# A change to a kernel

A Trainium2 kernel in raw Bass for eight cores. Each change is traced through the code before it is run; then its result is given, and at the end why.

## The inputs

From the reference program:

~~~python
D_MODEL = 2048
BATCH = 2
SEQ = 4096
DEPTH = 1
N_HEADS_MOBA = 8
HEAD_DIM_MOBA = 128
MOBA_BLOCK = 256
MOBA_TOPK = 3
MOBA_Q_CHUNK = 32
N_HEADS_RET = 8
HEAD_DIM_RET_QK = 128
HEAD_DIM_RET_V = 256
RET_CHUNK = 128
ROPE_BASE = 10000.0
N_GROUPS = 4
EXPERTS_PER_GROUP = 8
N_EXPERTS = N_GROUPS * EXPERTS_PER_GROUP
EXPERT_TOPK = 2
D_EXPERT = 512
RMS_EPS = 1e-6
GN_EPS = 1e-6
NEG_BIG = -1e30
W_MOBA = N_HEADS_MOBA * HEAD_DIM_MOBA
W_RET_QK = N_HEADS_RET * HEAD_DIM_RET_QK
W_RET_V = N_HEADS_RET * HEAD_DIM_RET_V
IN_SIZES = (W_MOBA, W_MOBA, W_MOBA, W_RET_QK, W_RET_QK, W_RET_V, W_RET_V, D_MODEL, D_MODEL)
N_IN = sum(IN_SIZES)
kernel_name = "hybrid_moba_retention_hmoe_block"
def setup_inputs(seed: int = 0) -> dict:
    key = jax.random.key(seed)
    ks = jax.random.split(key, 16)
    f = jnp.float32
    n = jax.random.normal
    return {
        "x": n(ks[0], (BATCH, SEQ, D_MODEL), f),
        "norm_mix_w": 1.0 + 0.05 * n(ks[1], (DEPTH, D_MODEL), f),
        "w_in": n(ks[2], (DEPTH, D_MODEL, N_IN), f) * D_MODEL ** -0.5,
        "ret_gn_w": 1.0 + 0.05 * n(ks[3], (DEPTH, W_RET_V), f),
        "w_branch_moba": n(ks[4], (DEPTH, W_MOBA, D_MODEL), f) * W_MOBA ** -0.5,
        "w_branch_ret": n(ks[5], (DEPTH, W_RET_V, D_MODEL), f) * W_RET_V ** -0.5,
        "w_out": n(ks[6], (DEPTH, D_MODEL, D_MODEL), f) * D_MODEL ** -0.5,
        "norm_ffn_w": 1.0 + 0.05 * n(ks[7], (DEPTH, D_MODEL), f),
        "w_router_group": n(ks[8], (DEPTH, D_MODEL, N_GROUPS), f) * D_MODEL ** -0.5,
        "b_router_group": 0.01 * n(ks[9], (DEPTH, N_GROUPS), f),
        "w_router_expert": n(ks[10], (DEPTH, N_GROUPS, D_MODEL, EXPERTS_PER_GROUP), f) * D_MODEL ** -0.5,
        "b_router_expert": 0.01 * n(ks[11], (DEPTH, N_GROUPS, EXPERTS_PER_GROUP), f),
        "w_expert_gate": n(ks[12], (DEPTH, N_EXPERTS, D_MODEL, D_EXPERT), f) * D_MODEL ** -0.5,
        "w_expert_up": n(ks[13], (DEPTH, N_EXPERTS, D_MODEL, D_EXPERT), f) * D_MODEL ** -0.5,
        "w_expert_down": n(ks[14], (DEPTH, N_EXPERTS, D_EXPERT, D_MODEL), f) * D_EXPERT ** -0.5,
        "norm_final_w": 1.0 + 0.05 * n(ks[15], (D_MODEL,), f),
    }
~~~

## The kernel

This version passes the check below. Parts that the changes do not touch are left out, as marked.

~~~python
from contextlib import ExitStack
import numpy as np
import ml_dtypes
import concourse.bass as bass
import concourse.mybir as mybir
from concourse.bass_utils import run_bass_kernel_spmd
F32 = mybir.dt.float32
BF16 = mybir.dt.bfloat16
I32 = mybir.dt.int32
AF = mybir.ActivationFunctionType
ALU = mybir.AluOpType
D = 2048
NSLOT = 4096
NOWN = 1024
OWN0 = NSLOT - NOWN
NH = 8
NEXP = 32
DEXP = 512
SCALE = 128.0 ** -0.5
NEG = -30000.0
RMS_EPS = 1e-6
GN_EPS = 1e-6
NOV = 7
NWB = 8
NWE = 5
NBLK = 2 * NEXP + 2 * NOV
NCST = 76 + NBLK + NOV + 1 + 128 + 12
DECL = []
UNIQ = [0]
class Buf:
    __slots__ = ("name", "w", "r", "excl")
    def __init__(self, name, excl=False):
        self.name = name
        self.w = None
        self.r = {}
        self.excl = excl
class Sched:
    ENG = ("pe", "dve", "act", "pool", "sp")
    def __init__(self, nc):
        self.nc = nc
        self.eng = {"pe": nc.tensor, "dve": nc.vector, "act": nc.scalar,
                    "pool": nc.gpsimd, "sp": nc.sync}
        self.sem = {e: nc.alloc_semaphore("s_" + e) for e in self.ENG}
        self.cnt = {e: 0 for e in self.ENG}
        self.waited = {}
        self.dsem = {}
        self.dcnt = {}
        self.ninst = 0
    def _wait(self, x, tok):
        if tok is None:
            return
        if tok[0] == "dma":
            _, slot, val = tok
            key = (x, "dma", slot)
            if self.waited.get(key, 0) >= val:
                return
            self.eng[x].wait_ge(self.dsem[slot], val)
            self.waited[key] = val
        else:
            e, val = tok
            if e == x and x == "pe":
                return
            key = (x, e)
            if self.waited.get(key, 0) >= val:
                return
            self.eng[x].wait_ge(self.sem[e], val)
            self.waited[key] = val
    def _deps(self, x, reads, writes):
        for b in reads:
            self._wait(x, b.w)
            if b.excl:
                for t in b.r.values():
                    if t[0] != x:
                        self._wait(x, t)
        for b in writes:
            self._wait(x, b.w)
            for t in b.r.values():
                self._wait(x, t)
    @staticmethod
    def _commit(tok, reads, writes):
        k = tok[:-1]
        for b in reads:
            b.r[k] = tok
        for b in writes:
            b.w = tok
            b.r = {}
    def op(self, x, fn, reads=(), writes=()):
        self._deps(x, reads, writes)
        ins = fn(self.eng[x])
        self.cnt[x] += 1
        ins.then_inc(self.sem[x], 1)
        tok = (x, self.cnt[x])
        self._commit(tok, reads, writes)
        self.ninst += 1
        return tok
    def dma(self, q, slot, out, in_, reads=(), writes=()):
        if slot not in self.dsem:
            self.dsem[slot] = self.nc.alloc_semaphore("d_" + slot)
            self.dcnt[slot] = 0
        self._deps(q, reads, writes)
        ins = self.eng[q].dma_start(out=out, in_=in_)
        self.dcnt[slot] += 16
        ins.then_inc(self.dsem[slot], 16)
        tok = ("dma", slot, self.dcnt[slot])
        self._commit(tok, reads, writes)
        self.ninst += 1
        return tok
    def barrier(self):
        for x in self.ENG:
            for e in self.ENG:
                if self.cnt[e] > 0:
                    self._wait(x, (e, self.cnt[e]))
            for slot, v in self.dcnt.items():
                self._wait(x, ("dma", slot, v))
def build(upto="full", debug=False, nheads=NH):
    nc = bass.Bass("TRN2", target_bir_lowering=False)
    S = Sched(nc)
    DECL.clear()
    early = upto in ("p0", "p1")
    def din(name, shape, dt=F32):
        DECL.append(name)
        return nc.dram_tensor(name, list(shape), dt, kind="ExternalInput")
# ... lines 123 to 134 left out
    dmask_d = din("dmask", [128, 256], BF16).ap()
    if not early:
        wbm = din("wbm", [1024, D]).ap()
        wbr = din("wbr", [D, D]).ap()
        wout = din("wout", [D, D]).ap()
        wr36_d = din("wr36", [D, 36]).ap()
        br36_d = din("br36", [1, 36])
        weg = din("weg", [NEXP, D, DEXP]).ap()
        weu = din("weu", [NEXP, D, DEXP]).ap()
        wed = din("wed", [NEXP, DEXP, D]).ap()
        nw2_d = din("nw2", [1, D])
        cst_d = din("cst", [128, NCST]).ap()
        cstb_d = din("cstb", [128, 256], BF16).ap()
        out = nc.dram_tensor("out", [NOWN, D], F32, kind="ExternalOutput").ap()
    hT_scr = nc.dram_tensor("hT_scr", [8 * 128, 8192], BF16).ap()
    oy_scr = nc.dram_tensor("oy_scr", [3072, NOWN], BF16).ap()
    h_scr = nc.dram_tensor("h_scr", [OWN0, D], BF16).ap()
    b_hs = [Buf(f"hs{t}") for t in range(24)]
    b_scr = [Buf(f"scr{g}") for g in range(8)]
    b_oy = Buf("oy")
    if not early:
        MATS = (weg.rearrange("e (g p t) n -> e p g (t n)", p=128, t=2), weu.rearrange("e (g p t) n -> e p g (t n)", p=128, t=2),
                wed.rearrange("e (q p) n -> e p q n", p=128))
    dbg = {}
    pb = [nc.alloc_psum_tensor(f"pb{i}", [128, 512], F32) for i in range(8)]
    b_pb = [Buf(f"pb{i}", excl=True) for i in range(8)]
    def pbf(i):
        return pb[i][:, :].bitcast(BF16)
    def sb(name, shape, dt=F32):
        return nc.alloc_sbuf_tensor("s_" + name, list(shape), dt)
    ident = sb("ident", [128, 128], BF16); b_ident = Buf("ident")
    S.dma("sp", "c0_1", ident[:, :], ident_d[:, :], writes=[b_ident])
    def rms_tile(src_ap, b_src, junk, b_junk, st, b_st, j):
        S.op("act", lambda e: e.activation(out=junk[:, :], in_=src_ap, func=AF.Square,
                                           accum_out=st[:, 2 * j:2 * j + 1]),
             reads=[b_src], writes=[b_junk, b_st])
        S.op("act", lambda e: e.activation(out=st[:, 2 * j:2 * j + 1], in_=st[:, 2 * j:2 * j + 1],
                                           func=AF.Sqrt, scale=1.0 / D, bias=RMS_EPS),
             reads=[b_st], writes=[b_st])
        S.op("dve", lambda e: e.reciprocal(out=st[:, 2 * j + 1:2 * j + 2], in_=st[:, 2 * j:2 * j + 1]),
             reads=[b_st], writes=[b_st])
    tp_cnt = [0]
    def transpose_tile(hb, b_hb, dst_fn, b_dst_fn, banks=(0, 1, 2, 3, 4, 5, 6, 7)):
        for cq in range(4):
            bk = banks[tp_cnt[0] % len(banks)]
# ... lines 180 to 191 left out
    def tmp01(name, shape, dt=F32):
        UNIQ[0] += 1
        return es01.enter_context(nc.sbuf_tensor(f"t{UNIQ[0]}_" + name, list(shape), dt))
    arena = nc.alloc_sbuf_tensor("s_arena", [128, 49152], BF16)
    def aview(off, a, b):
        return arena[:, off:off + a * b].rearrange("p (a b) -> p a b", b=b)
    W1b = aview(30720, 16, 1152); b_W1 = [Buf(f"W1b{i}") for i in range(9)]
    hTg = [aview(8192 * i, 16, 512) for i in range(2)]
    PW = [aview(16384 + o_, n_, 256) for o_, n_ in ((0, 16), (4096, 16), (8192, 8), (10240, 16))]
    b_PW = [[Buf(f"PW{i}_{j}") for j in range(4)] for i in range(2)]
    PWK = [PW]
# ... lines 203 to 205 left out
    def load_w1(h):
        for col, wd, off in ((1024 + h * 128, 128, 128), (4096 + h * 128, 128, 384), (2048 + h * 128, 128, 512), (5120 + h * 256, 256, 640),
                             (h * 128, 128, 0), (3072 + h * 128, 128, 256), (7168 + h * 256, 256, 896)):
            S.dma("pool", f"wq{off}", W1b[:, :, off:off + wd], w_in[:, col:col + wd].rearrange("(c p) n -> p c n", p=128),
                  writes=b_W1[off // 128:(off + wd) // 128])
    def load_fc(fp):
        k = fp % 2
        s_ = slice(fp * 256, (fp + 1) * 256)
        for j, v in enumerate((w_in[:, 9216 + fp * 256:9216 + (fp + 1) * 256], w_in[:, 11264 + fp * 256:11264 + (fp + 1) * 256],
                               wbm[:, s_], wbr[:, s_])):
            S.dma("pool", f"fw{k}_{j}", PWK[k][j][:, :, :], v.rearrange("(c p) n -> p c n", p=128),
                  writes=[b_PW[k][j]] + (b_ring + b_tab if fp == 0 else []))
    load_w1(0)
    if True:
      with ExitStack() as es:
        def tmp(name, shape, dt=F32):
            UNIQ[0] += 1
            return es.enter_context(nc.sbuf_tensor(f"t{UNIQ[0]}_" + name, list(shape), dt))
# ... lines 224 to 227 left out
        b_c1 = Buf("c1")
        S.dma("sp", "c1_4", dT[:, :, :], dT_d[:, :, :], writes=[b_c1])
        S.dma("sp", "c1_5", cols[:, :, :], cols_d[:, :, :], writes=[b_c1])
        S.dma("sp", "c1_6", pmask[:, :, :], pmask_d[:, :, :], writes=[b_c1])
        S.dma("sp", "c1_7", selhot[:, :, :], selhot_d[:, :, :], writes=[b_c1])
        S.dma("sp", "c1_8", dmask[:, :], dmask_d[:, :], writes=[b_c1])
        S.dma("sp", "c1_9", gnwB[:, :], bass.AP(gnw_d, 0, [[0, 128], [1, D]]), writes=[b_c1])
        b_hTg = [[Buf(f"hTg{i}_{j}") for j in range(8)] for i in range(2)]
        rto = tmp("rto", [128, 2, NOWN]); b_rto = Buf("rto")
        S.dma("sp", "rto", rto[:, :, :], rot_d[:, :, :], writes=[b_rto])
        KT = tmp("KT", [128, NSLOT], BF16); b_KT = [Buf(f"KT{g}") for g in range(8)]
        V = tmp("V", [128, 32, 129], BF16); b_V = [Buf(f"V{g}") for g in range(8)]
        QT = tmp("QT", [128, NOWN], BF16); b_QT = Buf("QT")
        QRT = tmp("QRT", [128, NOWN], BF16); b_QRT = Buf("QRT")
        KRT = tmp("KRT", [128, NOWN], BF16); b_KRT = Buf("KRT")
        KZ = [tmp(f"KZ{i}", [128, 4, 128], BF16) for i in range(2)]; b_KZ = [Buf(f"KZ{i}") for i in range(2)]
# ... lines 244 to 254 left out
        PT = [N8[:, 3072:3584], N8[:, 3584:4096], tmp("PT2", [128, 512], BF16)[:, :]]; b_PT = [Buf(f"PT{i}") for i in range(3)]
# ... lines 256 to 268 left out
        AT = U16[:, 2048:4096].rearrange("p (a b) -> p a b", b=128)
# ... lines 270 to 277 left out
        hslot += [(x_[:, :, :].rearrange("p a b -> p (a b)"), bl_) for x_, bl_ in ((RVo, b_RVo), (SGo, b_SGo), (Rb, b_Rb))]
        S.op("pool", lambda e: e.memset(V[:, :, :], 1.0), writes=b_V)
        rc = [0]
        bkc = [0]
        def nb():
            bkc[0] += 1
            return bkc[0] % 4
        def rotary_evac(bk, dst_ap, b_dst, o0):
# ... lines 286 to 293 left out
            S.op("dve", lambda e: e.tensor_tensor(out=t2[r][64:128, :], in0=pb[bk][0:64, :], in1=rti[64:128, 1, :], op=ALU.mult),
                 reads=[b_pb[bk], b_rti], writes=[b_t2[r]])
            S.op("pool", lambda e: e.tensor_tensor(out=dst_ap, in0=t1[r][:, :], in1=t2[r][:, :], op=ALU.add),
                 reads=[b_t1[r], b_t2[r]], writes=[b_dst])
        def proj_fm(col, hti, b_hti):
            bk = nb()
            for c in range(16):
                S.op("pe", lambda e: e.matmul(pb[bk][:, :], lhsT=W1b[:, c, col:col + 128], rhs=hti[:, c, :],
                                              start=(c == 0), stop=(c == 15)),
                     reads=[b_W1[col // 128]] + b_hti, writes=[b_pb[bk]])
            return bk
        def retA(h):
            for n in range(8):
                cs = slice(n * 128, (n + 1) * 128)
                bk = nb()
                S.op("pe", lambda e: e.matmul(pb[bk][:, 0:128], lhsT=KRT[:, cs], rhs=QRT[:, cs], start=True, stop=True),
                     reads=[b_KRT, b_QRT], writes=[b_pb[bk]])
                S.op("dve", lambda e: e.tensor_tensor(out=STb8[:, n, :], in0=pb[bk][:, 0:128], in1=dT[:, h, :], op=ALU.mult),
                     reads=[b_pb[bk], b_c1], writes=[b_STb8[n]])
            for n in range(8):
                cs = slice(n * 128, (n + 1) * 128)
                r = n % 2
                bi_, bc_ = nb(), nb()
                S.op("pe", lambda e: e.matmul(pb[bc_][:, 0:256], lhsT=QRT[:, cs], rhs=Rb[:, n, :], start=True, stop=True),
                     reads=[b_QRT, b_Rb[n]], writes=[b_pb[bc_]])
                S.op("pe", lambda e: e.matmul(pb[bi_][:, 0:256], lhsT=STb8[:, n, :], rhs=RVo[:, n, :], start=True, stop=True),
                     reads=[b_STb8[n], b_RVo[n]], writes=[b_pb[bi_]])
                S.op("act", lambda e: e.activation(out=tcx[r][:, :], in_=pb[bc_][:, 0:256], func=AF.Copy, scale=cols[:, 0, h:h + 1]),
                     reads=[b_pb[bc_], b_c1], writes=[b_tcx[r]])
                S.op("dve", lambda e: e.tensor_tensor(out=osb8[:, n, :], in0=pb[bi_][:, 0:256], in1=tcx[r][:, :], op=ALU.add),
                     reads=[b_pb[bi_], b_tcx[r]], writes=[b_osb8[n]])
        def retB(h):
# ... lines 326 to 332 left out
            for n in range(8):
                S.op("dve", lambda e: e.tensor_scalar(out=osb8[:, n, :], in0=osb8[:, n, :], scalar1=gst8[:, n, 6:7],
                                                      scalar2=gst8[:, n, 9:10], op0=ALU.subtract, op1=ALU.mult),
                     reads=[b_osb8[n], b_gst8[n]], writes=[b_osb8[n]])
                S.op("pool", lambda e: e.tensor_tensor(out=yb8[:, n, :], in0=osb8[:, n, :], in1=SGo[:, n, :], op=ALU.mult),
                     reads=[b_osb8[n], b_SGo[n]], writes=[b_yb8[n]])
        def retC(h):
            for n in range(8):
                cs = slice(n * 128, (n + 1) * 128)
                tb = nb()
                tpv = pbf(tb)[:, 0:256].rearrange("p (a b) -> p a b", b=128)
                for k2 in range(2):
                    S.op("pe", lambda e: e.transpose(out=tpv[:, k2, :], in_=yb8[:, n, k2 * 128:(k2 + 1) * 128], identity=ident[:, :]),
                         reads=[b_yb8[n], b_ident], writes=[b_pb[tb]])
                S.op("act", lambda e: e.copy(out=YRTs[:, :, cs], in_=tpv), reads=[b_pb[tb]], writes=[b_YRTs])
            S.dma("sp", "yr", oy_scr[1024 + h * 256:1024 + (h + 1) * 256, :].rearrange("(k p) t -> p k t", p=128),
                  YRTs[:, :, :], reads=[b_YRTs], writes=[b_oy])
        def load_grp(g, gi):
            S.dma("sp", f"hl{gi}", hTg[gi].rearrange("p a b -> p (a b)"), hT_scr[g * 128:(g + 1) * 128, :],
                  reads=[b_scr[g]], writes=b_hTg[gi])
        def load_tab(h, g):
            S.dma("sp", f"tb{g % 2}", tab[g % 2].rearrange("p a b -> p (a b)"), rtab_d[h, g], writes=[b_tab[g % 2]])
        def load_htok(g):
            for tl in range(4):
                t = 4 * g + tl
                S.dma("sp", f"ht{t % 5}", ring[t % 5], h_scr[t * 128:(t + 1) * 128, :], reads=[b_hs[t]], writes=[b_ring[t % 5]])
        def hsl(h, t):
            if h > 0:
                return hslot[t % 5]
            return hslot[t % 8] if t < 24 else hslot[(t - 24) % 5]
        def p0_x(t):
            if t < 32:
                S.dma("sp", f"x{t % 2}", xst[t % 2], xs[t * 128:(t + 1) * 128, :], writes=b_xst[t % 2])
        def p0_a(t):
# ... lines 367 to 377 left out
            if t < 24:
                S.dma("sp", f"hk{t % 4}", h_scr[t * 128:(t + 1) * 128, :], hb, reads=b_hb, writes=[b_hs[t]])
            p0_x(t + 2)
        def p0_t(t):
# ... lines 382 to 397 left out
            if tl == 3:
                S.dma("pool", f"hs{gi}", hT_scr[g * 128:(g + 1) * 128, :], hTg[gi].rearrange("p a b -> p (a b)"), reads=b_hTg[gi], writes=[b_scr[g]])
        def amm(h, g):
            kz = g % 2
            for tl in range(4):
                t = 4 * g + tl
                hb, b_hb = hsl(h, t)
                for j in range(4):
                    S.op("pe", lambda e: e.matmul(pb[4 + j][:, :], lhsT=KZ[kz][:, tl, :], rhs=hb[:, 512 * j:512 * (j + 1)],
                                                  start=(t == 0), stop=(t == 23)),
                         reads=[b_KZ[kz]] + b_hb, writes=[b_pb[4 + j]])
        def past_vrk(h, g, tl, gi):
# ... lines 410 to 433 left out
            S.op("act", lambda e: e.copy(out=V[:, t - 1:t + 1, 0:128], in_=pv_[:, :, 128:256]), reads=[b_pb[bk]], writes=[b_V[g]])
            S.op("pool", lambda e: e.tensor_tensor(out=KZ[kp][:, tl - 1:tl + 1, :], in0=t1v, in1=t2v, op=ALU.add),
                 reads=[b_t1[r], b_t2[r]], writes=[b_KZ[kp]])
        def own_v(h, g, tl, gi):
# ... lines 438 to 452 left out
            S.op("act", lambda e: e.activation(out=sil[si][:, :], in_=pb[bk2][:, 0:256], func=AF.Silu), reads=[b_pb[bk2]], writes=[b_sil[si]])
            S.op("pool", lambda e: e.tensor_tensor(out=SGo[:, n, :], in0=sil[si][:, :], in1=gnwB[:, h * 256:(h + 1) * 256], op=ALU.mult),
                 reads=[b_sil[si], b_c1], writes=[b_SGo[n]])
        def a_evict():
            for j in range(4):
                if j % 2 == 0:
                    S.op("act", lambda e: e.copy(out=Abf[:, 512 * j:512 * j + 512], in_=pb[4 + j][:, :]), reads=[b_pb[4 + j]], writes=[b_osb8[j]])
                else:
                    S.op("dve", lambda e: e.tensor_copy(out=Abf[:, 512 * j:512 * j + 512], in_=pb[4 + j][:, :]), reads=[b_pb[4 + j]], writes=[b_osb8[j]])
# ... lines 462 to 474 left out
        def r_mm():
            bk = nb()
            for c in range(16):
                S.op("pe", lambda e: e.matmul(pb[bk][:, 0:256], lhsT=AT[:, c, :], rhs=W1b[:, c, 640:896], start=(c == 0), stop=(c == 15)),
                     reads=b_osb8[4 + 2 * (c // 8):6 + 2 * (c // 8)] + b_W1[5:7], writes=[b_pb[bk]])
            S.op("dve", lambda e: e.tensor_copy(out=Rst[0][:, :], in_=pb[bk][:, 0:256]), reads=[b_pb[bk]], writes=[b_R[0]])
        def kz_own(h, g):
            gi = g % 2
            tb = nb()
            tpv = pbf(tb)[:, 0:512].rearrange("p (a b) -> p a b", b=128)
            for tl in range(4):
                o_ = (g - 6) * 512 + tl * 128
                S.op("pe", lambda e: e.transpose(out=tpv[:, tl, :], in_=KRT[:, o_:o_ + 128], identity=ident[:, :]),
                     reads=[b_KRT, b_ident], writes=[b_pb[tb]])
            S.op("act", lambda e: e.activation(out=KZ[gi][:, :, :], in_=tpv, func=AF.Copy, scale=cols[:, 1, h:h + 1]),
                 reads=[b_pb[tb], b_c1], writes=[b_KZ[gi]])
        def u_mm(g):
            gi = g % 2
            for tl in range(4 if g == 6 else 3):
                n = (g - 6) * 4 + tl
                S.op("pe", lambda e: e.matmul(pb[4 + n // 2][:, 256 * (n % 2):256 * (n % 2) + 256], lhsT=KZ[gi][:, tl, :], rhs=RVo[:, n, :],
                                              start=True, stop=True),
                     reads=[b_KZ[gi], b_RVo[n]], writes=[b_pb[4 + n // 2]])
        def chain(h, n0, n1):
            for n in range(n0, n1):
                S.op("dve", lambda e: e.tensor_copy(out=Rb[:, n, :], in_=Rst[n % 2][:, :]), reads=[b_R[n % 2]], writes=[b_Rb[n]])
                if n < 7:
                    S.op("dve", lambda e: e.scalar_tensor_tensor(out=Rst[(n + 1) % 2][:, :], in0=Rst[n % 2][:, :], scalar=cols[:, 2, h:h + 1],
                                                                 in1=pb[4 + n // 2][:, 256 * (n % 2):256 * (n % 2) + 256], op0=ALU.mult, op1=ALU.add),
                         reads=[b_pb[4 + n // 2], b_c1, b_R[n % 2]], writes=[b_R[(n + 1) % 2]])
# ... lines 505 to 527 left out
        def gate2(h):
            for qt in range(8):
                qs = slice(qt * 128, (qt + 1) * 128)
                tb = nb()
                S.op("pe", lambda e: e.transpose(out=pbf(tb)[:, 0:128], in_=selbp8[:, qt, :], identity=ident[:, :]),
                     reads=[b_selbp8[qt], b_ident], writes=[b_pb[tb]])
                S.op("act", lambda e: e.copy(out=maskT[0:16, qs], in_=pbf(tb)[0:16, 0:128]), reads=[b_pb[tb]], writes=[b_maskT])
        vb = [0]
        trc = [0]
        late = []
        p0_x(0)
        p0_x(1)
        load_tab(0, 0)
        for t in range(4):
            p0_a(t)
            p0_t(t)
        for h in range(nheads):
            order = list(range(8)) if h in (0, nheads - 1) else [0, 1, 2, 6, 3, 4, 5, 7]
            ga = 7 if h < nheads - 1 else 6
            pa = None
            for pos, g in enumerate(order):
                own = g >= 6
                gi = pos % 2
                if h > 0 and 1 <= pos < 7:
                    load_grp(order[pos + 1], (pos + 1) % 2)
                if g + 1 < 6:
                    load_tab(h, g + 1)
                gs_ = slice(g * 512, (g + 1) * 512)
                o0 = (g - 6) * 512
                pre = h == 0 and g < 7
                if pre:
                    p0_a(4 * g + 4)
                bk = proj_fm(128, hTg[gi], b_hTg[gi])
                S.op("act", lambda e: e.copy(out=KT[:, gs_], in_=pb[bk][:, :]), reads=[b_pb[bk]], writes=[b_KT[g]])
                S.op("dve", lambda e: e.tensor_reduce(out=kms[:, 2 * g:2 * g + 2],
                                                      in_=pb[bk][:, :].rearrange("p (a b) -> p a b", b=256),
                                                      axis=mybir.AxisListType.X, op=ALU.add),
                     reads=[b_pb[bk]], writes=[b_kms])
                while late:
                    late.pop(0)()
                if pa is not None:
                    amm(h, pa)
                pa = None if own else g
                if g == ga:
                    a_evict()
                if h > 0 and g < 6:
                    load_htok(g)
                if h > 0 and pos in (1, 2, 3):
                    (retA, retB, retC)[pos - 1](h - 1)
                if own:
# ... lines 578 to 583 left out
                    if g == 7:
                        if h == 0:
                            S.op("pool", lambda e: e.memset(N8[:, :], 0.0), writes=[b_nw1, b_maskT, b_OATs] + b_selbp8 + b_PT[0:2])
                        gate1(h)
                    if g == ga:
# ... lines 589 to 601 left out
                        if tl == 1 and g == 7:
                            gate2(h)
                        if tl == 1 and g == 7 and ga == 7:
                            u_mm(6)
                            chain(h, 0, 4)
                        if tl == 2 and (g == 7 or ga == 6 or h == 0):
                            kz_own(h, g)
                    else:
                        past_vrk(h, g, tl, gi)
                    if pre:
                        p0_t(4 * g + 4 + tl)
            u_mm(7)
            chain(h, 4, 8)
            if h + 1 < nheads:
                load_grp(0, 0)
                load_grp(1, 1)
                load_tab(h + 1, 0)
            if h + 1 == nheads:
                retA(h)
            if h + 1 < nheads:
                load_w1(h + 1)
            else:
                if not early:
                    load_fc(0)
                retB(h)
            stbanks = (0, 1, 6)
            stc = [0]
            obanks = (2, 3, 6, 7)
            qkc = [0]
            for P in range(2):
                items = []
                for kt in range(24):
                    items.append(dict(kt=kt, q0=512 * P, w=512, mask=("sel", kt // 2),
                                      pv=[(128 * a_, obanks[a_], False) for a_ in range(4)]))
                for qb in range(2):
                    i = 2 * P + qb
                    oa_, ob_ = obanks[2 * qb], obanks[2 * qb + 1]
                    for kt in range(24, 24 + 2 * i):
                        items.append(dict(kt=kt, q0=256 * i, w=256, mask=("sel", kt // 2), pv=[(0, oa_, False), (128, ob_, False)]))
                    items.append(dict(kt=24 + 2 * i, q0=256 * i, w=256, mask=("dm",), pv=[(0, oa_, True), (128, ob_, False)]))
                    items.append(dict(kt=24 + 2 * i + 1, q0=256 * i + 128, w=128, mask=("dm",), pv=[(0, ob_, True)]))
                first = {ob: True for ob in obanks}
                def emit_qk(it):
# ... lines 645 to 662 left out
                def emit_pv(it):
                    kt, pi = it["kt"], it["pi"]
                    g_ = kt // 4
                    for pc, ob, last in it["pv"]:
                        S.op("pe", lambda e: e.matmul(pb[ob][:, 0:129], lhsT=PT[pi][:, pc:pc + 128], rhs=V[:, kt, :],
                                                      start=first[ob], stop=last),
                             reads=[b_PT[pi], b_V[g_]], writes=[b_pb[ob]])
                        first[ob] = False
# ... lines 671 to 690 left out
                def outp(P=P, h=h):
                    for a_ in range(4):
                        qt = 4 * P + a_
                        ri = a_
                        tb = 4 + trc[0] % 2
                        trc[0] += 1
                        S.op("pe", lambda e: e.transpose(out=pbf(tb)[:, 0:128], in_=OAt[ri][:, :], identity=ident[:, :]),
                             reads=[b_OAt[ri], b_ident], writes=[b_pb[tb]])
                        S.op("act", lambda e: e.copy(out=OATs[:, qt * 128:(qt + 1) * 128], in_=pbf(tb)[:, 0:128]),
                             reads=[b_pb[tb]], writes=[b_OATs])
                    if P == 1:
                        S.dma("sp", "oa", oy_scr[h * 128:(h + 1) * 128, :], OATs[:, :], reads=[b_OATs], writes=[b_oy])
                late.append(outp)
        while late:
            late.pop(0)()
        retC(nheads - 1)
        S.barrier()
    b_Wbf = [Buf(f"Wbf{i}") for i in range(NWB)]
    b_xres = [Buf(f"xres{t}") for t in range(8)]
    sig_f = AF.Sigmoid
    if True:
        bufA = nc.alloc_sbuf_tensor("s_bufA", [128, 16, NOWN], BF16)
        nc_mix = bufA
        Wob0 = nc.alloc_sbuf_tensor("s_Wbf2", [128, 8192], BF16)[:, :]
        def load_wo(cg, ap, b_):
            S.dma("pool", f"wg{WOS[cg]}", ap.rearrange("p (c n) -> p c n", n=512), wout[:, cg * 512:(cg + 1) * 512].rearrange("(c p) n -> p c n", p=128),
                  writes=[b_])
        WOS = (2, 3, 4, 2)
        b_mixT = [Buf(f"mixT{i}") for i in range(2)]
        with ExitStack() as es:
            def tmp(name, shape, dt=F32):
                UNIQ[0] += 1
                return es.enter_context(nc.sbuf_tensor(f"t{UNIQ[0]}_" + name, list(shape), dt))
            OAT = tmp("OAT", [128, 8, NOWN], BF16); YRT = tmp("YRT", [128, 16, NOWN], BF16); b_OA = Buf("OA"); b_YR = [Buf("YR0"), Buf("YR1")]
            mixT = nc_mix; b_hTo = [Buf("hTo0"), Buf("hTo1")]
            S.dma("sp", "oal", OAT[:, :, :], oy_scr[0:1024, :].rearrange("(k p) t -> p k t", p=128), reads=[b_oy], writes=[b_OA])
            for k8 in range(2):
                S.dma("sp", f"yrl{k8}", YRT[:, 8 * k8:8 * k8 + 8, :],
                      oy_scr[1024 + 1024 * k8:2048 + 1024 * k8, :].rearrange("(k p) t -> p k t", p=128), reads=[b_oy], writes=[b_YR[k8]])
            w1f = arena[:, 30720:49152]
            PWK.append([aview(30720 + o_, n_, 256) for o_, n_ in ((0, 16), (4096, 16), (8192, 8), (10240, 16))])
            sg = [w1f[:, 14336 + 1024 * i:15360 + 1024 * i].bitcast(F32) for i in range(4)]; b_sg = [Buf(f"sg{i}") for i in range(4)]
            tt = [tmp(f"tt{i}", [128, 512]) for i in range(4)]; b_tt = [Buf(f"tt{i}") for i in range(4)]
            for fc in range(16):
                k = (fc // 2) % 2
                co = (fc % 2) * 128
                Wg1, Wg2, Wm, Wr = PWK[k]
                if fc % 2 == 0 and fc + 2 < 16:
                    load_fc(fc // 2 + 1)
                if fc == 12:
                    load_wo(0, Wob0, b_Wbf[2])
                for th in range(2):
                    base = 4 * th
                    for j, W_ in ((0, Wg1), (1, Wg2)):
                        for c in range(16):
                            S.op("pe", lambda e: e.matmul(pb[base + j][:, :], lhsT=W_[:, c, co:co + 128], rhs=hTg[th][:, c, :],
                                                          start=(c == 0), stop=(c == 15)),
                                 reads=[b_PW[k][j], b_hTo[th]], writes=[b_pb[base + j]])
                for th in range(2):
                    ts_ = slice(th * 512, (th + 1) * 512)
                    st_ = th
                    base = 4 * th
                    for c in range(8):
                        S.op("pe", lambda e: e.matmul(pb[base + 2][:, :], lhsT=Wm[:, c, co:co + 128], rhs=OAT[:, c, ts_], start=(c == 0), stop=(c == 7)),
                             reads=[b_PW[k][2], b_OA], writes=[b_pb[base + 2]])
                    for c in range(16):
                        S.op("pe", lambda e: e.matmul(pb[base + 3][:, :], lhsT=Wr[:, c, co:co + 128], rhs=YRT[:, c, ts_], start=(c == 0), stop=(c == 15)),
                             reads=[b_PW[k][3], b_YR[c // 8]], writes=[b_pb[base + 3]])
                    i0, i1 = 2 * st_, 2 * st_ + 1
                    S.op("act", lambda e: e.activation(out=sg[i0], in_=pb[base][:, :], func=sig_f), reads=[b_pb[base]], writes=[b_sg[i0]])
                    S.op("act", lambda e: e.activation(out=sg[i1], in_=pb[base + 1][:, :], func=sig_f), reads=[b_pb[base + 1]], writes=[b_sg[i1]])
                    S.op("dve", lambda e: e.tensor_tensor(out=tt[i0][:, :], in0=pb[base + 2][:, :], in1=sg[i0], op=ALU.mult),
                         reads=[b_pb[base + 2], b_sg[i0]], writes=[b_tt[i0]])
                    S.op("dve", lambda e: e.tensor_tensor(out=tt[i1][:, :], in0=pb[base + 3][:, :], in1=sg[i1], op=ALU.mult),
                         reads=[b_pb[base + 3], b_sg[i1]], writes=[b_tt[i1]])
                    S.op("pool", lambda e: e.tensor_tensor(out=mixT[:, fc, ts_], in0=tt[i0][:, :], in1=tt[i1][:, :], op=ALU.add),
                         reads=[b_tt[i0], b_tt[i1]], writes=[b_mixT[th]])
            S.barrier()
        x_scr = nc.dram_tensor("x_scr", [NOWN, D], F32).ap()
        h2_scr = nc.dram_tensor("h2_scr", [NOWN, D], BF16).ap()
        y_scr = nc.dram_tensor("y_scr", [2 * NOWN, D], F32).ap()
        b_xsc = [Buf(f"xsc{t}") for t in range(8)]
        b_h2 = [Buf(f"h2_{t}") for t in range(8)]
        Wbf = [bufA[:, 8 * i:8 * i + 8, :].rearrange("p a b -> p (a b)") for i in range(2)]
        Wbf += [Wob0] + [arena[:, 32768 + 8192 * i:40960 + 8192 * i] for i in range(2)]
        NB = NBLK
        b_ovq = [[Buf(f"ovq{i}_{q}") for q in range(8)] for i in range(NWB)]
        idx_t = nc.alloc_sbuf_tensor("s_gidx", [128, NB], I32); oidx_t = nc.alloc_sbuf_tensor("s_oidx", [128, NB], I32)
        wcol = nc.alloc_sbuf_tensor("s_wcol", [128, NB], F32); ovr8 = nc.alloc_sbuf_tensor("s_ovr8", [128, 8 * NOV], I32)
        ovr4 = nc.alloc_sbuf_tensor("s_ovr4", [128, 4 * NOV], I32)
        b_idx = Buf("idx"); b_wcol = Buf("wcol"); b_ovr = Buf("ovr")
        steps = []
        ovn = 0
        for e_ in range(NEXP):
            steps.append(("m", e_))
            if (e_ + 1) * NOV // NEXP > ovn:
                steps.append(("o", ovn))
                ovn += 1
        assert ovn == NOV
        SORD = [3, 4, 2, 0, 1] + list(range(NWE, NWB))
        SLOT = [SORD[i % NWB] for i in range(3 * len(steps))]
        def load_at(j, k):
            si, m = divmod(j, 3)
            kind, v = steps[si]
            if kind == "o":
                load_ov(v, m, k)
                return
            parts = 4 if m == 2 else 8
            S.dma("pool", f"wg{k}", Wbf[k].rearrange("p (g x) -> p g x", g=parts), MATS[m][v], writes=[b_Wbf[k]] + alias[k])
        alias = {k: [] for k in range(NWB)}
        xres = arena[:, 0:32768].bitcast(F32).rearrange("p (a b) -> p a b", b=D)
        for i in range(NWB - NWE):
            Wbf.append(xres[:, 2 * i:2 * i + 2, :].rearrange("p a b -> p (a b)").bitcast(BF16))
            alias[NWE + i] = [b_xres[2 * i], b_xres[2 * i + 1]]
        es_c = ExitStack()
        def ctmp(name, shape, dt=F32):
            UNIQ[0] += 1
            return es_c.enter_context(nc.sbuf_tensor(f"t{UNIQ[0]}_" + name, list(shape), dt))
        wr36s = ctmp("wr36s", [128, 16, 36]); wr36b = ctmp("wr36b", [128, 16, 36], BF16); b_wr36 = Buf("wr36")
        brB = ctmp("brB", [128, 36]); b_brB = Buf("brB")
        nw2B = ctmp("nw2B", [128, D]); b_nw2B = Buf("nw2B")
        cst = ctmp("cst", [128, NCST]); b_cst = Buf("cst")
        cstb = ctmp("cstb", [128, 256], BF16); b_cstb = Buf("cstb")
        with ExitStack() as es:
            def tmp(name, shape, dt=F32):
                UNIQ[0] += 1
                return es.enter_context(nc.sbuf_tensor(f"t{UNIQ[0]}_" + name, list(shape), dt))
            for t in range(8):
                S.dma("sp", f"xr{t}", xres[:, t, :], xs[OWN0 + t * 128:OWN0 + (t + 1) * 128, :], writes=[b_xres[t]])
            S.dma("sp", "wr36", wr36s[:, :, :].rearrange("p (g t) n -> p g (t n)", t=2),
                  wr36_d.rearrange("(g p t) n -> p g (t n)", p=128, t=2), writes=[b_wr36])
            S.dma("sp", "brB", brB[:, :], bass.AP(br36_d, 0, [[0, 128], [1, 36]]), writes=[b_brB])
            S.dma("sp", "nw2B", nw2B[:, :], bass.AP(nw2_d, 0, [[0, 128], [1, D]]), writes=[b_nw2B])
            S.dma("sp", "cst", cst[:, :], cst_d[:, :], writes=[b_cst])
            S.dma("sp", "cstb", cstb[:, :], cstb_d[:, :], writes=[b_cstb])
            S.op("dve", lambda e: e.tensor_copy(out=wr36b[:, :, :], in_=wr36s[:, :, :]), reads=[b_wr36], writes=[b_wr36])
            bc_ = [0]
            for cg in (1, 2):
                load_wo(cg, Wbf[WOS[cg]], b_Wbf[WOS[cg]])
            for cg in range(4):
                if cg == 1:
                    load_wo(3, Wbf[2], b_Wbf[2])
                if cg >= 2:
                    load_at(cg - 2, SLOT[cg - 2])
                Wo = Wbf[WOS[cg]].rearrange("p (c n) -> p c n", n=512)
                for t in range(8):
                    bk = bc_[0] % 8
                    bc_[0] += 1
                    for c in range(16):
                        S.op("pe", lambda e: e.matmul(pb[bk][:, :], lhsT=mixT[:, c, t * 128:(t + 1) * 128], rhs=Wo[:, c, :],
                                                      start=(c == 0), stop=(c == 15)),
                             reads=[b_Wbf[WOS[cg]]] + b_mixT, writes=[b_pb[bk]])
                    S.op("dve", lambda e: e.tensor_tensor(out=xres[:, t, cg * 512:(cg + 1) * 512], in0=pb[bk][:, :],
                                                          in1=xres[:, t, cg * 512:(cg + 1) * 512], op=ALU.add),
                         reads=[b_pb[bk], b_xres[t]], writes=[b_xres[t]])
            S.barrier()
    OVW = (weg.rearrange("e (g p t) n -> (e g p) (t n)", p=128, t=2), weu.rearrange("e (g p t) n -> (e g p) (t n)", p=128, t=2),
           wed.rearrange("e (q p) n -> (e q p) n", p=128))
    BCR = {}
    def bc_reg(bound):
        if bound not in BCR:
            BCR[bound] = nc.gpsimd.alloc_register(f"bc{bound}")
            nc.gpsimd.reg_mov(BCR[bound], bound)
        return BCR[bound]
    def idma(slot, reads, writes, bound, **kw):
        if slot not in S.dsem:
            S.dsem[slot] = nc.alloc_semaphore("d_" + slot)
            S.dcnt[slot] = 0
        S._deps("pool", reads, writes)
        if S.dcnt[slot]:
            S._wait("pool", ("dma", slot, S.dcnt[slot]))
        ins = nc.gpsimd.indirect_dma_start(bounds_check=bc_reg(bound), oob_is_err=False, **kw)
        S.dcnt[slot] += 16
        ins.then_inc(S.dsem[slot], 16)
        S._commit(("dma", slot, S.dcnt[slot]), reads, writes)
    def load_ov(s, m, k):
        parts, w = (4, 2048) if m == 2 else (8, 1024)
        ix = ovr4 if m == 2 else ovr8
        for q in range(parts):
            idma(f"ov{m}_{q}", [b_ovr], [b_Wbf[k]] + alias[k] if q == 0 else [],
                 out=Wbf[k][:, w * q:w * (q + 1)], out_offset=None,
                 in_=OVW[m], in_offset=bass.IndirectOffsetOnAxis(ap=ix[:, parts * s + q:parts * s + q + 1], axis=0),
                 bound=NEXP * 128 * parts - 1)
            b_ovq[k][q].w = ("dma", f"ov{m}_{q}", S.dcnt[f"ov{m}_{q}"])
    for j in range(2, NWE):
        load_at(j, SLOT[j])
    with ExitStack() as es:
        def tmp(name, shape, dt=F32):
            UNIQ[0] += 1
            return es.enter_context(nc.sbuf_tensor(f"t{UNIQ[0]}_" + name, list(shape), dt))
# ... lines 881 to 898 left out
        def n2_b(t):
            hk = t % 2
            transpose_tile(hb[hk], b_hb[hk], lambda cq: h2T[hk][:, 4 * cq:4 * cq + 4, :],
                           lambda cq: b_h2T[hk][cq], banks=(0, 1, 2, 3, 4, 5))
            rb_ = (6, 7)[t % 2]
            for c in range(16):
                S.op("pe", lambda e: e.matmul(pb[rb_][:, 0:36], lhsT=h2T[hk][:, c, :], rhs=wr36b[:, c, :],
                                              start=(c == 0), stop=(c == 15)),
                     reads=[b_h2T[hk][c // 4], b_wr36], writes=[b_pb[rb_]])
            S.op("dve", lambda e: e.tensor_tensor(out=Ls[:, t, :], in0=pb[rb_][:, 0:36], in1=brB[:, :], op=ALU.add),
                 reads=[b_pb[rb_], b_brB], writes=[b_L])
# ... lines 910 to 916 left out
        AX = mybir.AxisListType.X
# ... lines 918 to 921 left out
        POS = tmp("POS", [128, 8, 32]); b_POS = Buf("POS")
        NE = tmp("NE", [128, 8, 32]); b_NE = Buf("NE")
        OVT = tmp("OVT", [128, NOV, 32]); b_OVT = Buf("OVT")
        OVI = tmp("OVI", [128, NOV, 12]); ovp = tmp("ovp", [128, 2, NOV]); b_OVI = Buf("OVI")
        sm = tmp("sm", [128, 24, 8]); b_sm = Buf("sm")
        def vop(fn, reads=(), writes=(), eng="dve"):
            S.op(eng, fn, reads=reads, writes=writes)
        def bl(ap, n):
            return ap.unsqueeze(2).to_broadcast([128, 8, n])
        def bm(ap, n):
            return ap.unsqueeze(1).to_broadcast([128, 8, n])
# ... lines 933 to 946 left out
        def v_(fn, eng="dve", extra=()):
            S.op(eng, fn, reads=rl + list(extra), writes=[b_R, b_sm])
        def argmax_onehot(src, n, wts, m_out, oh_out, tmp_):
            v_(lambda e: e.tensor_reduce(out=m_out, in_=src, axis=AX, op=ALU.max))
            v_(lambda e: e.tensor_tensor(out=tmp_, in0=src, in1=bl(m_out, n), op=ALU.is_equal))
            v_(lambda e: e.tensor_tensor(out=tmp_, in0=tmp_, in1=bm(wts, n), op=ALU.mult))
            v_(lambda e: e.tensor_reduce(out=sm[:, 23, :], in_=tmp_, axis=AX, op=ALU.max))
            v_(lambda e: e.tensor_tensor(out=oh_out, in0=tmp_, in1=bl(sm[:, 23, :], n), op=ALU.is_equal))
# ... lines 955 to 1043 left out
        OHL = hb[0][:, :].rearrange("p (a b) -> p a b", b=128); b_OHL = b_hb[0]
        EQ = tmp("EQ", [128, 16, NB], BF16); b_EQ = Buf("EQ")
# ... lines 1046 to 1066 left out
        LL = junk[:, :].bitcast(F32)[:, 0:5 * NB]; b_LL = b_junk
# ... lines 1068 to 1083 left out
    with ExitStack() as es:
        def tmp(name, shape, dt=F32):
            UNIQ[0] += 1
            return es.enter_context(nc.sbuf_tensor(f"t{UNIQ[0]}_" + name, list(shape), dt))
        NXG = 4
        NY = 5
        Xg = [tmp(f"Xg{i}", [128, D], BF16) for i in range(NXG)]; b_Xg = [Buf(f"Xg{i}") for i in range(NXG)]
        XT = [tmp(f"XT{i}", [128, 16, 128], BF16) for i in range(2)]; b_XT = [[Buf(f"XT{i}_{j}") for j in range(2)] for i in range(2)]
# ... lines 1092 to 1105 left out
        NU = len(units)
        NS = len(steps)
        xl = [0]
        def gather(u):
            if u >= NU:
                return
            b = units[u][1]
            i = u % NXG
            idma(f"gx{i}", [b_idx] + b_h2, [b_Xg[i]], out=Xg[i][:, :], out_offset=None, in_=h2_scr[:, :],
                 in_offset=bass.IndirectOffsetOnAxis(ap=idx_t[:, b:b + 1], axis=0), bound=NOWN - 1)
# ... lines 1116 to 1128 left out
        def gateup(u):
            i = u % 2
            kg, ku, kd = SLOT[3 * units[u][0]:3 * units[u][0] + 3]
            for kk, bk in ((kg, 2 + 2 * i), (ku, 3 + 2 * i)):
                wv = Wbf[kk].rearrange("p (c n) -> p c n", n=512)
                for c in range(16):
                    S.op("pe", lambda e: e.matmul(pb[bk][:, :], lhsT=XT[i][:, c, :], rhs=wv[:, c, :], start=(c == 0), stop=(c == 15)),
                         reads=[b_XT[i][c // 8], b_Wbf[kk]] + b_ovq[kk], writes=[b_pb[bk]])
            S.op("act", lambda e: e.activation(out=silt[i][:, :], in_=pb[2 + 2 * i][:, :], func=AF.Silu),
                 reads=[b_pb[2 + 2 * i]], writes=[b_silt[i]])
            S.op("dve", lambda e: e.tensor_tensor(out=actb[i][:, :], in0=pb[3 + 2 * i][:, :], in1=silt[i][:, :], op=ALU.mult),
                 reads=[b_pb[3 + 2 * i], b_silt[i]], writes=[b_actb[i]])
        def turn(u):
            i = u % 2
            bk = 2 + 2 * i
            tp4 = pbf(bk)[:, 0:512].rearrange("p (a b) -> p a b", b=128)
            for q in range(4):
                S.op("pe", lambda e: e.transpose(out=tp4[:, q, :], in_=actb[i][:, q * 128:(q + 1) * 128], identity=ident[:, :]),
                     reads=[b_actb[i], b_ident], writes=[b_pb[bk]])
            S.op("act", lambda e: e.copy(out=actT[i][:, :, :], in_=tp4), reads=[b_pb[bk]], writes=[b_actT[i]])
# ... lines 1149 to 1173 left out
        def refill(j):
            if j + NWB < 3 * NS:
                load_at(j + NWB, SLOT[j + NWB])
            else:
                xload(SLOT[j])
        def xload(k):
            for half in range(2):
                t = xl[0]
                if t >= 8:
                    return
                xl[0] += 1
                xslots.append(k)
                ap = Wbf[k].bitcast(F32)[:, half * D:(half + 1) * D]
                bx = Buf(f"xf{t}")
                S.dma("sp", f"xf{t}", ap, x_scr[t * 128:(t + 1) * 128, :], reads=[b_xsc[t]], writes=[b_Wbf[k], bx] if half == 0 else [bx])
                xfin[t] = (ap, bx)
# ... lines 1190 to 1206 left out
    with ExitStack() as es:
        def tmp(name, shape, dt=F32):
            UNIQ[0] += 1
            return es.enter_context(nc.sbuf_tensor(f"t{UNIQ[0]}_" + name, list(shape), dt))
# ... lines 1211 to 1219 left out
        def fin_load(t):
            k = t % nf
            k1 = k
            S.dma("sp", f"fy{k}", y0[k], y_scr[t * 128:(t + 1) * 128, :], writes=[b_y0[k]])
            S.dma("act", f"fz{k1}", y1[k1], y_scr[NOWN + t * 128:NOWN + (t + 1) * 128, :], writes=[b_y1[k1]])
# ... lines 1225 to 1339 left out
_NC_CACHE = {}
def kernel(**inputs):
    in_maps = make_in_maps(**inputs)
    if "full" not in _NC_CACHE:
        _NC_CACHE["full"] = build("full")[0]
    nc = _NC_CACHE["full"]
    res = run_bass_kernel_spmd(nc, in_maps, core_ids=list(range(8)))
    outp = np.zeros((2, 4096, D), np.float32)
    for c in range(8):
        b, qi = divmod(c, 4)
        outp[b, qi * 1024:(qi + 1) * 1024] = res.results[c]["out"]
    return outp
~~~

## The check

Each version is built for the chip and then run in the instruction-level simulator with its race detector on. The run must end, and the outputs must be finite and agree with the reference within bounds. A version can fail by a data race, a semaphore race, a deadlock, NaN or inf, wrong values, a read of memory that it has not written, or a refusal by the build. The simulator fills memory that was never written with NaN and refuses most reads of bytes that still belong to an earlier tile.

## Change 1, to the kernel above

~~~diff
--- before.py
+++ after.py
@@ -153,8 +153,20 @@
     b_scr = [Buf(f"scr{g}") for g in range(8)]
     b_oy = Buf("oy")
     if not early:
+        pcw = nc.dram_tensor("pcw", [NEXP, 128, 8192], BF16).ap()
         MATS = (weg.rearrange("e (g p t) n -> e p g (t n)", p=128, t=2), weu.rearrange("e (g p t) n -> e p g (t n)", p=128, t=2),
                 wed.rearrange("e (q p) n -> e p q n", p=128))
+    b_pc = [Buf(f"pc{i}") for i in range(NEXP)]
+    pcn = [0]
+    def precast():
+        e_ = pcn[0]
+        if e_ >= NEXP:
+            return
+        pcn[0] += 1
+        slot = f"pc{e_ % 4}"
+        if slot in S.dcnt:
+            S._wait("pool", ("dma", slot, S.dcnt[slot]))
+        S.dma("pool", slot, pcw[e_].rearrange("p (q n) -> p q n", n=2048), MATS[2][e_], writes=[b_pc[e_]])
     dbg = {}
     pb = [nc.alloc_psum_tensor(f"pb{i}", [128, 512], F32) for i in range(8)]
     b_pb = [Buf(f"pb{i}", excl=True) for i in range(8)]
@@ -552,6 +564,8 @@
                     load_grp(order[pos + 1], (pos + 1) % 2)
                 if g + 1 < 6:
                     load_tab(h, g + 1)
+                if g == 6:
+                    precast()
                 gs_ = slice(g * 512, (g + 1) * 512)
                 o0 = (g - 6) * 512
                 pre = h == 0 and g < 7
@@ -620,6 +634,8 @@
                 retA(h)
             if h + 1 < nheads:
                 load_w1(h + 1)
+                precast()
+                precast()
             else:
                 if not early:
                     load_fc(0)
@@ -737,6 +753,8 @@
                 Wg1, Wg2, Wm, Wr = PWK[k]
                 if fc % 2 == 0 and fc + 2 < 16:
                     load_fc(fc // 2 + 1)
+                if fc % 2 == 1:
+                    precast()
                 if fc == 12:
                     load_wo(0, Wob0, b_Wbf[2])
                 for th in range(2):
@@ -794,6 +812,9 @@
             kind, v = steps[si]
             if kind == "o":
                 load_ov(v, m, k)
+                return
+            if m == 2:
+                S.dma("sp", f"wl{k}", Wbf[k], pcw[v], reads=[b_pc[v]], writes=[b_Wbf[k]] + alias[k])
                 return
             parts = 4 if m == 2 else 8
             S.dma("pool", f"wg{k}", Wbf[k].rearrange("p (g x) -> p g x", g=parts), MATS[m][v], writes=[b_Wbf[k]] + alias[k])
~~~

### Trace

1. Hunks, in order.
 - Hunk 1: new DRAM tensor `pcw` [32, 128, 8192] BF16, `b_pc[0..31]`, counter `pcn`, and `precast()`, which casts `MATS[2][e_]` into `pcw[e_]` on the pool queue under semaphore slots `pc0`..`pc3`.
 - Hunk 2: `if g == 6: precast()` in the head loop's group loop.
 - Hunk 3: two `precast()` calls next to `load_w1(h + 1)`.
 - Hunk 4: `if fc % 2 == 1: precast()` in the 16-trip mix loop.
 - Hunk 5: in `load_at`, a main step's `m == 2` matrix now comes from `pcw[v]` on sp with slot `wl{k}`, writing `b_Wbf[k]` and `alias[k]`.

2. Shapes and legality of the precast DMA. `wed.rearrange("e (q p) n -> e p q n", p=128)` on [32, 512, 2048] gives [128, 4, 2048] per expert. `pcw[e_].rearrange("p (q n) -> p q n", n=2048)` on [128, 8192] also gives [128, 4, 2048]. The source is FP32 and the destination BF16, so the DMA casts. The Trainium skill (DMA: Bandwidth & Descriptors) ties casting to GpSimd-issued DMAs, and this one is on `"pool"`. The rule is kept.

3. Shapes of the new load. `Wbf[k]` is [128, 8192] BF16 in each slot: `bufA[:, 8*i:8*i+8, :]` is 8 × 1024, `Wob0` is 8192, the arena slices are 8192, and the xres ones are 2 × 2048 FP32 bitcast to 8192 BF16. `pcw[v]` is [128, 8192] BF16. There is no cast, so sp may issue it. The layout matches the old one: column 2048·q + n holds row 128·q + p of `wed`, in both versions.

4. Does the slot reuse of `pc0`..`pc3` mix two DMAs in one count? For e_ = 0..3 the slot is new, so `slot in S.dcnt` is false and no wait is made. For e_ = 4, slot `pc0` has count 16, and `S._wait("pool", ("dma", "pc0", 16))` holds pool until the first has landed; the count then goes to 32. For e_ = 29, slot `pc1` is e_ = 1, 5, ..., 29, each waiting for the one before. Only one DMA per semaphore is in flight, which settles it.

5. Can the sp load race with what occupies slot k? `S.dma("sp", f"wl{k}", ...)` passes through `_deps` with `writes=[b_Wbf[k]] + alias[k]`, so sp waits for the last writer token and for every reader token. Take j = 2: `SORD[2]` = 2, so k = 2, whose earlier content is `load_wo(3, Wbf[2], b_Wbf[2])`. That load's PE readers precede `S.barrier()`, and `for j in range(2, NWE)` is emitted after it. A later trip, j = 5 (step 1's gate), is on pool and unchanged. j = 8 is slot `SORD[0]` = 3, expert 2's down matrix; sp waits for the PE readers of expert 0's gate in slot 3, recorded in `b_Wbf[3].r`.

6. What if the slot last held an overflow load? `load_ov` records `b_Wbf[k]` only for q = 0, the rest in `b_ovq[k][q]`. `gateup` reads `[b_Wbf[kk]] + b_ovq[kk]`, so PE has waited for all eight parts before its reader token enters `b_Wbf[kk].r`. For a down slot the reader is in `down`, whose lines are left out, so nothing is claimed there. In the other direction, `load_ov`'s first `idma` waits on pool for the `wl{k}` token held in `b_Wbf[k].w`, and the other parts follow on pool's instruction stream after that wait.

7. `wl{k}` reuse: two `wl3` loads are separated by the PE readers of the first, which waited for its full 16. The second cannot be issued while the first is in flight.

8. Does sp's new waiting deadlock? Every token that `_deps` waits on belongs to an instruction already emitted, and each queue runs in emission order, so a cycle would need a wait on a later instruction. None is emitted that way by the printed lines. Pool's new waits are for DMAs already issued.

9. Who writes `pcw[v]` before the load reads it? The only writer is `precast()`, which handles one expert per call from `pcn[0]` upwards, so the calls have to be counted.
 - Hunk 2: `order` is `list(range(8))` or `[0, 1, 2, 6, 3, 4, 5, 7]`; each holds 6 once. With `nheads` = 8 that is 8 calls.
 - Hunk 3: under `if h + 1 < nheads`, h = 0..6, two calls each: 14 calls.
 - Hunk 4: fc = 1, 3, ..., 15: 8 calls.

 Head 0 takes expert 0 at g = 6 and experts 1, 2 after `load_w1(1)`. Head 6 takes 18, then 19, 20. Head 7 takes 21 only. The mix loop takes 22 at fc = 1 and 29 at fc = 15. The sum is 8 + 14 + 8 = 30, against `NEXP` = 32. The guard `if e_ >= NEXP` is never reached.

10. Could other calls supply the missing two? The diff shows every added line, and no other hunk calls `precast()`; the left-out lines belong to the earlier kernel, which had no such function. So `pcw[30]` and `pcw[31]` have no writer.

11. Are they read? `for e_ in range(NEXP): steps.append(("m", e_))` includes ("m", 30) and ("m", 31). Step 30 comes after the overflow steps inserted before it: at e_ = 29, 30 · 7 // 32 = 6, so six "o" steps precede, giving si = 36 and j = 3·36 + 2 = 110. Expert 31 is si = 37, j = 113. Both are under 3 · 39 = 117, and `refill(j)` issues `load_at(j + NWB, ...)` while `j + NWB < 3 * NS`. In `load_at`, kind is "m" and m is 2, so the sp DMA reads `pcw[30]`, then `pcw[31]`. `b_pc[30].w` is None, and `_wait` returns at `if tok is None`, so nothing stops the read.

12. What follows: 256 KiB-scale rows of unwritten DRAM, NaN in the simulator, are read as down weights for experts 30 and 31. Earlier experts 0..29 are ordered both by `reads=[b_pc[v]]` and by the `S.barrier()` after the mix loop, which waits every DMA slot.

 Correction to the size given: each missing expert is 128 × 8192 × 2 bytes, 2 MiB.

13. Weighing. Casting, layout, slot reuse and queue ordering close on the printed lines. The count of 30 calls against 32 experts does not, and it is certain on every schedule. The first symptom expected is the sp read of `pcw[30]`, memory never written; NaN in the outputs is its consequence and the nearest alternative label. The forecast is a failure by a read of unwritten memory.

Verdict before the run: it reads memory that it has not written, or goes out of bounds (chance of passing: 3 in 100).

### Result

The version produced NaN or inf.

~~~text
NonfiniteError: pcw has 1048576 nan elements, 100%
~~~

## Trying a fix

Step 9 found it: 8 + 14 + 8 = 30 `precast()` calls for `NEXP` = 32. The message's 1048576 NaN elements, 100%, are 128 × 8192, one whole `pcw[v]`, fitting the unwritten `pcw[30]` of step 11. Two calls beside `load_fc(0)` give head 7 the pair that heads 0 to 6 have.

~~~diff
--- before.py
+++ after.py
@@ -640,4 +640,6 @@
                 if not early:
                     load_fc(0)
+                    precast()
+                    precast()
                 retB(h)
             stbanks = (0, 1, 6)
~~~

Head 7 now takes experts 21, 22 and 23, and the mix loop takes 24 to 31, so 32 calls write all of `pcw` before the barrier and before any load of it. No semaphore slot or buffer is added, and `pc2` and `pc3` are waited for before reuse. The remaining risk is a second fault that the NaN read hid, in the sp loads of down weights or in the left-out `down` lines. It is judged small, since the printed dependencies cover the slots. Chance of passing: 90 in 100.

The patched version passed the check.

The run confirms that 32 calls write every slice that `load_at` reads, and it showed no race on the sp loads; the patched version was not run on a chip. The patch cures the fault and gives up no part of the change. The total is exact only at the default `nheads`: by the same count it is 3 · `nheads` + 8, so a build with fewer heads would still leave slices unwritten.

## Why change 1 failed

The deciding rule is in the code: every slice that is read needs a writer, and `reads=[b_pc[v]]` orders a load only after a writer that was emitted. For a slice without one, `b_pc[v].w` is None and `_wait` returns at once. Before the change `load_at` took the down matrices straight from the input `wed`, which needs no writer in the kernel. A chip would be harmed too (not run): arbitrary DRAM contents would serve as down weights for two experts.

The trace in hindsight. Steps 9 to 11 decided it and hold. Step 13 and the verdict had the mechanism but took the other label: the check reported the fault as NaN, found in `pcw` itself and not in the outputs.

Step 5 is false where it says "j = 5 (step 1's gate), is on pool and unchanged". 5 % 3 = 2, so j = 5 is expert 1's down matrix and goes through the new sp load; step 1's gate is j = 3.

Step 12's "256 KiB-scale" is wrong and was corrected there to 2 MiB, which recounts. Step 6 left the readers in `down` open; the patched version showed no race there, in simulation only.

To carry over. When a load is redirected to a scratch tensor filled by a counter that advances once per call scattered through loops, add up the calls over the real loop bounds and compare the sum with the number of slices read later. A dependency buffer whose writer is None gives no wait, so a missing writer passes silently through the build.
